# A change to a kernel

A Trainium2 kernel in raw Bass. Each change is traced through the code before it is run; then its result is given, and at the end why.

## The inputs

From the reference program:

~~~python
D_MODEL = 1024
BATCH = 1
SEQ = 256
DEPTH = 2
HEAD_DIM = 64
ROPE_DIM = HEAD_DIM // 4
ROPE_THETA = 500000.0
NORM_EPS = 1e-6
Q_BLOCK = 128
A_HEADS = D_MODEL // 128
A_WIDTH = A_HEADS * HEAD_DIM
A_PATTERNS = ((128, 1), (512, 4), (2048, 16))
B_WIDTH = D_MODEL - A_WIDTH
B_GROUP = 16
B_GROUPS = B_WIDTH // B_GROUP
B_STATE = 64
DT_MIN = 1e-3
DT_MAX = 1e-1
C_HEADS = D_MODEL // HEAD_DIM
C_NOPE = HEAD_DIM - ROPE_DIM
C_VDIM = HEAD_DIM
C_LATENT = D_MODEL // 4
IDX_HEADS = 8
IDX_DIM = 64
TOPK_MAX = 256
C_SPLITS = (C_HEADS * ROPE_DIM, C_HEADS * C_NOPE, C_LATENT, ROPE_DIM, IDX_HEADS * IDX_DIM, IDX_DIM)
C_IN = sum(C_SPLITS) + IDX_HEADS
FF_DENSE = ((8 * D_MODEL // 3 + 127) // 128) * 128
N_EXPERTS = 8
TOP_K_EXPERTS = 2
FF_EXPERT = 7 * D_MODEL // 2
kernel_name = 'hybrid_dilated_s5_dsa_moe_adaln'
~~~

The reference program's inputs, by name, type and shape:

~~~text
x: float32 [1, 256, 1024]
c: float32 [1, 1024]
w_ada: float32 [2, 1024, 6144]
b_ada: float32 [2, 6144]
g_mix: float32 [2, 1024]
g_ffn: float32 [2, 1024]
g_final: float32 [1024]
e_w_in: float32 [1, 1024, 2048]
e_w_out: float32 [1, 1024, 1024]
s5_a_re: float32 [1, 32, 64]
s5_a_im: float32 [1, 32, 64]
s5_log_dt: float32 [1, 32]
s5_b_re: float32 [1, 32, 64, 16]
s5_b_im: float32 [1, 32, 64, 16]
s5_c_re: float32 [1, 32, 16, 64]
s5_c_im: float32 [1, 32, 16, 64]
s5_d: float32 [1, 32, 16]
s5_w_glu: float32 [1, 512, 512]
s5_b_glu: float32 [1, 512]
ff_w_gate: float32 [1, 1024, 2816]
ff_w_up: float32 [1, 1024, 2816]
ff_w_down: float32 [1, 2816, 1024]
o_w_in: float32 [1, 1024, 1880]
o_w_out: float32 [1, 1024, 1024]
mla_g_kv: float32 [1, 256]
mla_w_uk: float32 [1, 256, 16, 48]
mla_w_uv: float32 [1, 256, 16, 64]
moe_w_router: float32 [1, 1024, 8]
moe_b_router: float32 [1, 8]
moe_w_gate: float32 [1, 8, 1024, 3584]
moe_w_up: float32 [1, 8, 1024, 3584]
moe_w_down: float32 [1, 8, 3584, 1024]
~~~

## The kernel

This version passes the check below. Parts that the changes do not touch are left out, as marked.

~~~python
import numpy as np
from contextlib import ExitStack
import concourse.bass as bass
from concourse import mybir
F32 = mybir.dt.float32
F32R = mybir.dt.float32r
U32 = mybir.dt.uint32
I32 = mybir.dt.int32
ALU = mybir.AluOpType
ACT = mybir.ActivationFunctionType
AX = mybir.AxisListType
P = 128
D = 1024
S = 256
NT = S // P
KD = D // P
# ... lines 17 to 35 left out
E = 8
# ... lines 37 to 40 left out
NCI = 4
# ... lines 42 to 50 left out
OVER = P
NLEV = 8
TWO_PI = (6.28125, 0.0019353071693331, 1.0253131677018246e-11)
C_ID, C_ONE, C_TRI = 0, P, 2 * P
# ... lines 55 to 61 left out
C_HM = C_SIN + NT * HALF
C_TOK = C_HM + 2
C_SEL = C_TOK + 2
NC = C_SEL + 1
# ... lines 66 to 94 left out
class Steps:
    def __init__(self, eng, sem):
        self.eng, self.sem, self.n = eng, sem, 0
# ... lines 98 to 102 left out
    def wait(self):
        if self.reg is None:
            self.eng.wait_ge(self.sem, self.n)
        else:
            self.eng.wait_ge(self.sem, self.reg * self.per + self.n)
    def enter(self, reg, first, per):
        self.reg, self.per, self.at = reg, per, self.n
        self.n -= first * per
    def leave(self, first, turns):
        assert self.n + first * self.per == self.at + self.per, (self.n, self.at, self.per)
        self.n = self.at + turns * self.per
        self.reg = None
def trunk(nc, A, out):
    ctx = ExitStack()
    with ctx:
        def sb(name, shape, dt=F32):
            return ctx.enter_context(nc.sbuf_tensor(name, shape, dt))
        def sem(name):
            return ctx.enter_context(nc.semaphore(name))
        cst = sb("cst", [P, NC])
# ... lines 123 to 127 left out
        bias_rows = sb("bias_rows", [P, P])
# ... lines 129 to 134 left out
        w_r = sb("w_r", [P, KD, E])
        b_r = sb("b_r", [P, E])
        g_kv = sb("g_kv", [P, 2])
        top_i = sb("top_i", [P, NT, E], U32)
        job_tab = sb("job_tab", [P, 3 * E], I32)
        AT_UT, AT_ADA, AT_WIDE, AT_WORK = 0, KD * S, KD * S + 6 * D, KD * S + 6 * D + 2 * SLOT
# ... lines 141 to 144 left out
        uT = at("uT", AT_UT, [P, KD, S])
# ... lines 146 to 151 left out
        ps = [ctx.enter_context(nc.psum_tensor(f"ps{i}", [P, 512], F32)) for i in range(8)]
        ident = cst[:, C_ID:C_ID + P]
        ones = cst[:, C_ONE:C_ONE + P]
        tri = cst[:, C_TRI:C_TRI + P]
        sel_col = cst[:, C_SEL:C_SEL + 1]
        def iota(n):
            return cst[:, C_IOTA:C_IOTA + n]
# ... lines 159 to 236 left out
        late_in = sem("late_in")
# ... lines 238 to 242 left out
        dve_steps, act_steps, pool_steps = sem("dve_steps"), sem("act_steps"), sem("pool_steps")
# ... lines 244 to 251 left out
        uT_ready = sem("uT_ready")
        mix_out_done = sem("mix_out_done")
        out_stored = sem("out_stored")
        tables_ready = sem("tables_ready")
# ... lines 256 to 268 left out
        router_done = sem("router_done")
        gap_ready = sem("gap_ready")
        gap_exp = sem("gap_exp")
        member_ready = sem("member_ready")
        pos_done = sem("pos_done")
        sel_ready = sem("sel_ready")
# ... lines 275 to 281 left out
        e_ready = sem("e_ready")
# ... lines 283 to 339 left out
        mid_e = cst[:, C_CNT:C_CNT + 512]
        sel = cst[:, C_ONE:C_ONE + NT * P].rearrange("p (t s) -> p t s", t=NT)
        selT = at("selT", AT_WORK + W3.at, [P, S], F32R)
        W3.take(S)
        info = W3.take(NT, 2)
        slot_info = W3.take(2)
        cur = W3.take(NT, 2)
        lg = W3.take(NT, E)
        top = W3.take(NT, E)
        rt = bias_rows[:, 0:NT * 48].rearrange("p (t i) -> p t i", t=NT)
# ... lines 350 to 355 stand in the diff
        stream = []
        fills = [0] * NS1
        users = {"weights": 0, "ada": 0, "split": 0}
        last = [None] * NS1
# ... lines 360 to 393 left out
        def ff_pieces(kind, b, slot, n=FW):
            if kind in ("gate", "up"):
                return [(block_ap(slot, KD, n), kp(A["ff_w_" + kind][0])[:, :, bass.ds(b * FW, n)])]
            return [(block_ap(slot, n // P, D), kp(A["ff_w_down"][0, bass.ds(b * FW, n), :]))]
        FFK = ("gate", "down", "up")
        ff_slot = {k: (n_item[0] + j) % NS0 for k, j in (("gate", 0), ("up", 1), ("down", 3))}
# ... lines 400 to 402 left out
        ff_first = ff_static(("gate", "up"), 0)
# ... lines 404 to 451 left out
        moe_c0 = users["split"]
        moe_fill0 = list(fills)
        moe_items = [("gate", 0), ("up", 0)]
        for b in range(1, MB):
            moe_items += [("gate", b), ("up", b), ("down", b - 1)]
# ... lines 457 to 466 left out
        def moe_chunk(slot, c):
# ... lines 468 to 516 left out
        def _(sp):
            def load(entry):
                slot, pieces, before = entry
                if before is not None:
                    sp.wait_ge(used[before[0]], before[1])
                for dst, src in pieces:
                    sp.dma_start(dst, src).then_inc(fill[slot], 16)
            def small(name, src):
                at_, n = rows_at[name]
                sp.dma_start(vec_rows[at_:at_ + n, :], src.rearrange("o (k p) -> (o k) p", p=P)).then_inc(rows_in, 16)
# ... lines 527 to 530 left out
            sp.dma_start(bias_rows[0:BROWS, :], A["b_ada"].rearrange("l (k p) -> (l k) p", p=P)).then_inc(bias_in, 16)
            for e in static_before[:n_first]:
                load(e)
            sp.dma_start(cst[:, P:C_COS], A["consts"][:, P:C_COS]).then_inc(tables_in, 16)
            for e in static_before[n_first:]:
                load(e)
            def ff_load(k, b, n=FW):
                pieces = ff_pieces("down", b - 1, ff_slot[k]) if k == "down" else ff_pieces(k, b, ff_slot[k], n)
                for dst, src in pieces:
                    sp.dma_start(dst, src).then_inc(fill[ff_slot[k]], 16)
            for k in FFK:
                sp.wait_ge(used[ff_last1[k][0]], ff_last1[k][1])
# ... lines 543 to 545 left out
            with sp.Fori(0, FB - 3) as i:
                for k in FFK:
                    sp.wait_ge(lo_ready, i * CB + (ff_chunks1 + ff_chunk[k] + NCI))
                    ff_load(k, i + 2)
            for k in FFK:
                sp.wait_ge(lo_ready, (FB - 3) * CB + (ff_chunks1 + ff_chunk[k] + NCI))
# ... lines 552 to 554 left out
            def moe_load(m, e):
                kind, b = moe_items[m]
                s = m % NS1
                if kind == "down":
                    src = A["moe_w_down"][0, bass.ds(e, 1), b * 512:(b + 1) * 512, :]
                    sp.dma_start(block_ap(s, 4, D), src.rearrange("e (k p) n -> p (e k) n", p=P)).then_inc(fill[s], 16)
                else:
                    src = A["moe_w_" + kind][0, bass.ds(e, 1), :, b * 512:(b + 1) * 512]
                    sp.dma_start(block_ap(s, KD, 512), src.rearrange("e (k p) n -> p (e k) n", p=P)).then_inc(fill[s], 16)
# ... lines 564 to 570 stand in the diff
                sp.wait_ge(lo_ready, e * CE + (moe_c0 + NCI * (m - NS1 + 1)))
            with sp.Fori(0, E - 1) as e:
                for m in range(NS1, NI):
                    moe_wait(m, e)
# ... lines 575 to 581 left out
            sp.wait_ge(tables_ready, 1)
            with sp.If(sp.value_load(job_tab[0:1, 2 * E:2 * E + 1], min_val=0, max_val=E) > 0):
                with sp.Fori(0, E) as e:
                    n_e = sp.value_load(job_tab[0:1, bass.ds(e, 1)], min_val=0, max_val=S)
                    with sp.If(n_e > OVER):
                        job = sp.value_load(job_tab[0:1, bass.ds(e + E, 1)], min_val=E, max_val=2 * E)
# ... lines 588 to 590 left out
            for t in range(NT):
                sp.wait_ge(y_final, t + 1)
                sp.dma_start(out_tok[:, t, :], final_y[:, t, :]).then_inc(out_stored, 16)
            sp.wait_ge(out_stored, 16 * NT)
        @block.gpsimd
        def _(pool):
            step = Steps(pool, pool_steps)
            par = lambda i: s5_p[:, i, :]
            def mul(o, a, b):
                step.wait()
                return step(nc.gpsimd.tensor_tensor(o, a, b, ALU.mult))
            def add(o, a, b):
                step.wait()
                return step(nc.gpsimd.tensor_tensor(o, a, b, ALU.add))
            def sub(o, a, b):
                step.wait()
                return step(nc.gpsimd.tensor_tensor(o, a, b, ALU.subtract))
            def affine(o, a, m, b):
                step.wait()
                return step(nc.gpsimd.tensor_scalar(o, a, m, b, ALU.mult, ALU.add))
            with nc.allow_non_contiguous_dma(reason="small parameters"):
                pool.dma_start(w_r[:, :, :], A["moe_w_router"][0].rearrange("(k p) e -> p k e", p=P)).then_inc(late_in, 16)
                pool.dma_start(b_r[:, :], A["moe_b_router"].broadcast_to([P, E])).then_inc(late_in, 16)
# ... lines 614 to 624 left out
            step.wait()
            nc.gpsimd.tensor_tensor(par(DEN), par(DEN), par(T2), ALU.add).then_inc(s5_den, 1)
            pool.wait_ge(cs_ready, 1)
            def power(n):
# ... lines 629 to 633 left out
                step.wait()
                nc.gpsimd.tensor_scalar(powers[:, n + 1, 1, :], par(T2), 2.0, 0.0, ALU.mult, ALU.add).then_inc(powers_ready, 1)
# ... lines 636 to 641 left out
            for i, (x, y, op) in enumerate(((0, 1, ALU.subtract), (1, 0, ALU.add))):
                mul(s5_t, f(FI), b_in[:, y, :, :])
                mul(b_bar[:, i, :, :], f(FR), b_in[:, x, :, :])
                step.wait()
# ... lines 646 to 661 left out
            pool.dma_start(gate_row[:, 0, :], A["g_final"].unsqueeze(0).broadcast_to([P, D])).then_inc(late_in, 16)
        @block.tensor
        def _(pe):
            mm = nc.tensor.matmul
# ... lines 666 to 705 left out
            def gate_of(i, part, bank):
                pe.wait_ge(part_ready, i + 1)
                mm(ps[bank][:, :], sel_col.broadcast_to([P, P]), part, start=True, stop=True).then_inc(mod_summed, 1)
# ... lines 709 to 760 left out
            mm(ps[6][:, 0:G_S5], row_one, row_dt, start=True, stop=True).then_inc(dt_ready, 1)
# ... lines 762 to 1028 left out
            def logits(pr):
# ... lines 1030 to 1033 left out
                for t in range(NT):
                    for i in range(2):
                        r = slice(HD * i, HD * i + HD)
                        w = mm(ps[2 + i][:, KOFF[t]:KOFF[t] + KEYS[t]], qiT[r, pr, t * P:(t + 1) * P], kiT[r, 0:KEYS[t]],
# ... lines 1038 to 1059 left out
            for i in range(4):
                t, half = i // 2, i % 2
                for k in range(2):
                    w = mm(ps[4 + i][:, 0:384], ckvT[:, k, t * P:(t + 1) * P], uk_ap[:, k, half * 384:(half + 1) * 384],
# ... lines 1064 to 1068 left out
            for i in range(4):
                t, half = i // 2, i % 2
                for k in range(2):
                    w = mm(ps[i][:, :], ckvT[:, k, t * P:(t + 1) * P], uv_ap[:, k, half * 512:(half + 1) * 512],
# ... lines 1073 to 1118 left out
            def o_out_part(n, t):
                ap, got = o_out[n]
                arrived(got)
                for k in range(KD):
                    w = mm(ps[4 + 2 * n + t][:, :], ctxT[:, k, t * P:(t + 1) * P], ap[:, k, :], start=k == 0, stop=k == KD - 1)
                w.then_inc(mix_out_done, 1)
            def router(t):
                pe.wait_ge(uT_ready, 40 + KD * (t + 1))
                for k in range(KD):
                    w = mm(ps[4][:, t * E:(t + 1) * E], uT[:, k, t * P:(t + 1) * P], w_r[:, k, :],
                           start=k == 0, stop=k == KD - 1)
                    release(w)
                return w
            pe.wait_ge(gate_ready, 6)
            o_out_part(0, 0)
            o_out_part(1, 0)
            o_out_part(0, 1)
# ... lines 1136 to 1153 stand in the diff
                        o = ps[6 + bank][:, k * P:(k + 1) * P]
                        d = slice((4 * bank + k) * P, (4 * bank + k + 1) * P)
# ... lines 1156 to 1161 stand in the diff
            eh = lambda k, t: e_hi[:, k, :]
            el = lambda k, t: e_lo[:, k, :]
            UF = FB * NT
            def expert(job, g, gather_next):
                def unit(b):
                    return job * MB + (UF + b)
                def chunks(kind, b):
# ... lines 1169 to 1174 stand in the diff
                    pe.wait_ge(mid_ready, unit(b) + 1)
                    for i in range(4):
                        w = tr(ps[2][:, i * P:(i + 1) * P], mid_e[:, i * P:(i + 1) * P])
                    w.then_inc(midT_done, 1)
                def down(b, cs=range(NCI)):
                    pe.wait_ge(midT_ready, unit(b) + 1)
                    for c in cs:
                        pe.wait_ge(lo_ready, chunks("down", b) + (c + 1))
                        for half in range(2):
                            n = slice(half * 512, (half + 1) * 512)
# ... lines 1185 to 1191 stand in the diff
                    if b == 0:
                        pe.wait_ge(mid_ready, unit(0))
                    if b == 1:
                        pe.wait_ge(selT_ready, job + 1)
# ... lines 1196 to 1205 left out
                    if b == 3 and gather_next:
                        pe.wait_ge(scatter_added, job * 4 + 4)
                        gather(g + 1)
# ... lines 1209 to 1211 left out
                down(MB - 1)
            def scatter(t, banks):
                for half in range(2):
                    n = slice(half * 512, (half + 1) * 512)
# ... lines 1216 to 1222 stand in the diff
            n_over = pe.value_load(job_tab[0:1, 2 * E:2 * E + 1], min_val=0, max_val=E)
            with pe.If(n_over > 0):
                with pe.Fori(0, E) as e:
                    n_e = pe.value_load(job_tab[0:1, bass.ds(e, 1)], min_val=0, max_val=S)
                    with pe.If(n_e > OVER):
                        job = pe.value_load(job_tab[0:1, bass.ds(e + E, 1)], min_val=E, max_val=2 * E)
                        pe.wait_ge(scatter_added, job * 4)
                        gather(job + 1)
                        expert(job, job + 1, False)
# ... lines 1232 to 1236 left out
        def _(act):
# ... lines 1238 to 1251 left out
            act.dma_start(cst[:, C_COS:], A["consts"][:, C_COS:]).then_inc(consts_in, 16)
# ... lines 1253 to 1270 left out
            def pads():
                act.wait_ge(s5_in, 16 * 4)
                act.wait_ge(consts_in, 16)
                for i in range(2):
                    for g in range(2):
                        fn(c_pad[:, i, :, g * P_S5:(g + 1) * P_S5], c_in[:, i, :, :], ACT.Copy,
                           scale=cst[:, C_HM + g:C_HM + g + 1]).then_inc(s5_pads, 1)
# ... lines 1278 to 1297 left out
            def rms(src, junk, width, t):
                step(fn(junk, src, ACT.Square, accum_out=stat[:, t:t + 1]))
                step.wait()
# ... lines 1301 to 1314 left out
            def norm_first_out():
                act.wait_ge(mod_ready, 1)
                for k in (0, 1, 4, 5):
                    act.wait_ge(hnT_done, k // 2 + 1)
                    fn(uT[:, k, :], ps[k // 2][:, (k % 2) * S:(k % 2 + 1) * S], ACT.Identity, scale=mod_a[:, 0, k:k + 1],
# ... lines 1320 to 1327 left out
            def norm_hi(n, t):
                norm_out(n, t, 4)
                act.wait_ge(uT_ready, KD * (2 * n + t))
                for half in range(2):
                    ks, ts = slice(4 * half, 4 * half + 4), slice(t * P, (t + 1) * P)
                    fn(x_hi[:, ks, ts], uT[:, ks, ts], ACT.Copy).then_inc(x_hi_ready, 1)
# ... lines 1334 to 1422 left out
            def item_high(q, slot, value, chunk, chunks=range(NCI)):
                arrived(slot, value)
                for c in chunks:
                    high(q + c, c, *chunk(slot, c))
# ... lines 1427 to 1454 left out
            with act.Fori(0, FB - 2) as i:
# ... lines 1456 to 1460 left out
            item_high(ff_last["down"][2], *ff_last["down"][:2], ff_half_chunk)
            roots()
            def o_high(it, chunks=range(NCI)):
                n, (slot, value, q) = it
                item_high(q, slot, value, ff_chunk_of(n), chunks)
# ... lines 1466 to 1546 left out
                if pair:
                    head_out(n - 1, ctxT, pair - 1)
            head_out(A_HEADS + C_HEADS - 1, ctxT, C_HEADS // 2 - 1)
            roots()
            for t in range(NT):
# ... lines 1552 to 1573 stand in the diff
                              job * (16 * PER) + (moe_fill0[m % NS1] + 16 * (m // NS1 + 1)), moe_chunk, cs)
                def silu_of(b):
                    act.wait_ge(chunk_done, job * CE + (moe_c0 + NCI * (moe_at["gate", b] + 1)))
                    act.wait_ge(midT_done, job * MB + (UF + b))
                    fn(mid_e[:, :], ps[0][:, :], ACT.Silu).then_inc(silu_done, 1)
                def midT_high_of(b):
# ... lines 1580 to 1589 stand in the diff
                        convert("up", b, (2, 3))
                        y_high(job, 1)
                    else:
                        convert("up", b)
                    if b == 4 and gather_next:
                        slots_in(g + 1)
                    if b:
                        midT_high_of(b - 1)
                        convert("down", b - 1, (0, 1))
                        silu_of(b)
                        convert("down", b - 1, (2, 3))
                convert("down", MB - 1, (0,))
                midT_high_of(MB - 1)
                convert("down", MB - 1, (1,))
                if gather_next:
                    act.wait_ge(chunk_done, job * CE + (moe_c0 + NCI * (moe_at["up", MB - 1] + 1)))
                    slots_high(g + 1)
                convert("down", MB - 1, (2, 3))
            def y_high(job, half):
# ... lines 1609 to 1617 stand in the diff
            with act.If(n_over > 0):
                with act.Fori(0, E) as e:
                    n_e = act.value_load(job_tab[0:1, bass.ds(e, 1)], min_val=0, max_val=S)
                    with act.If(n_e > OVER):
                        job = act.value_load(job_tab[0:1, bass.ds(e + E, 1)], min_val=E, max_val=2 * E)
                        slots_in(job + 1)
                        slots_high(job + 1)
                        expert(job, job + 1, False)
# ... lines 1626 to 1629 left out
        def _(dve):
# ... lines 1631 to 1633 left out
            def chained(ins):
                step(ins)
                step.wait()
            V.memset(row_one, 1.0)
            V.memset(eps[:, :], EPS).then_inc(eps_ready, 1)
            def columns(i, layer, summed, bank):
# ... lines 1640 to 1642 left out
                V.scalar_tensor_tensor(mod_a[:, i, :], m[:, 1, :], 1.0, g_col[:, 2 * i + layer, :], ALU.add,
                                       ALU.mult).then_inc(mod_ready, 1)
            def low(q, c, src, n=P):
                dve.wait_ge(hi_ready, q + 1)
                f = src.free_size()
                V.tensor_tensor(w_lo[0:n, c, 0:f], src, w_hi[0:n, c, 0:f].bitcast(F32), ALU.subtract).then_inc(lo_ready, 1)
            def item_low(q, slot, chunk, chunks=range(NCI)):
                for c in chunks:
                    low(q + c, c, *chunk(slot, c))
# ... lines 1652 to 1657 left out
            def norm_first_out():
                for k in (2, 3, 6, 7):
                    dve.wait_ge(hnT_done, k // 2 + 1)
                    V.tensor_scalar(uT[:, k, :], ps[k // 2][:, (k % 2) * S:(k % 2 + 1) * S], mod_a[:, 0, k:k + 1],
                                    mod_b[:, 0, k:k + 1], ALU.mult, ALU.add).then_inc(uT_ready, 1)
            def norm_out(n, t, base=0):
                m = n % 2
                dve.wait_ge(hnT_done, 4 * n + 2 * t + 2)
                for k in range(4, KD):
                    V.tensor_scalar(uT[:, k, t * P:(t + 1) * P], ps[base + 2 * t + 1][:, (k - 4) * P:(k - 3) * P],
                                    mod_a[:, m, k:k + 1], mod_b[:, m, k:k + 1], ALU.mult, ALU.add).then_inc(uT_ready, 1)
            def norm_split(n, t):
                norm_out(n, t, 4)
                for half in range(2):
                    dve.wait_ge(x_hi_ready, 4 * (n - 1) + 2 * t + half + 1)
                    ks, ts = slice(4 * half, 4 * half + 4), slice(t * P, (t + 1) * P)
                    V.tensor_tensor(x_lo[:, ks, ts], uT[:, ks, ts], x_hi[:, ks, ts].bitcast(F32), ALU.subtract).then_inc(x_ready, 1)
            def rope(dst, src, t, n, sem_):
# ... lines 1676 to 1679 left out
                chained(V.tensor_tensor(dst[:, :, 0:HALF], a, b, ALU.subtract))
                step(V.tensor_tensor(a, x2, cos(t, n), ALU.mult))
                chained(V.tensor_tensor(b, x1, sin(t, n), ALU.mult))
                V.tensor_tensor(dst[:, :, HALF:ROPE], a, b, ALU.add).then_inc(sem_, 1)
            def heads(ap, n):
                return ap.rearrange("p (h d) -> p h d", h=n)
            def mask_max(n, neg):
# ... lines 1687 to 1690 left out
                for t in range(NT):
                    c = slice(KOFF[t], KOFF[t] + KEYS[t])
                    step(V.tensor_tensor_reduce(out=sm[:, q, c], in0=ps[n % 2][:, c], in1=neg[:, c], scale=1.0, scalar=NEG,
                                                op0=ALU.add, op1=ALU.max, accum_out=stat[:, 6 + 2 * q + t:7 + 2 * q + t]))
                step.wait()
                V.tensor_scalar(stat[:, 12 + 2 * q:14 + 2 * q], stat[:, 6 + 2 * q:8 + 2 * q], -SC, None,
                                ALU.mult).then_inc(max_ready, 1)
            def weights_sum(n, l1):
# ... lines 1699 to 1701 left out
                if not l1:
                    for t in range(NT):
                        x = sm[:, q, KOFF[t]:KOFF[t] + KEYS[t]]
                        c = cst[:, C_CNT + KOFF[t]:C_CNT + KOFF[t] + KEYS[t]]
                        step(V.tensor_tensor_reduce(out=x, in0=x, in1=c, scale=1.0, scalar=0.0, op0=ALU.mult, op1=ALU.add,
                                                    accum_out=den[:, t:t + 1]))
                    step.wait()
                V.reciprocal(rden, den).then_inc(rden_ready, 1)
            def residual(t, gates, m, banks, base=None):
                dve.wait_ge(gate_ready, gates)
                for n in range(2):
# ... lines 1713 to 1717 left out
                    V.tensor_tensor(x, x, y, ALU.add).then_inc(h_ready, 1)
# ... lines 1719 to 1722 left out
            V.tensor_scalar(par(KK), par(ANG), 1 / (2 * np.pi), ROUND, ALU.mult, ALU.add).then_inc(s5_x, 1)
# ... lines 1724 to 1736 left out
            V.tensor_scalar(powers[:, 0, 0, :], par(CS), -2.0, 1.0, ALU.mult, ALU.add).then_inc(cs_ready, 1)
# ... lines 1738 to 1789 left out
            def turn(j):
# ... lines 1791 to 1795 left out
                step.wait()
# ... lines 1797 to 1799 left out
                V.tensor_tensor(s5_v[:, 1, :], bu[:, 1, :], rotB[:, 0, :], ALU.subtract).then_inc(bu_used, 1)
                step.wait()
# ... lines 1802 to 1812 left out
            def y_before_gelu(t):
                dve.wait_ge(y_part_done, 4 * t + 4)
                V.scalar_tensor_tensor(s5_y[:, t, :], s_inT[:, t, :], s5_d[:, t:t + 1], ps[7][:, (t % 2) * S:(t % 2 + 1) * S],
                                       ALU.mult, ALU.add).then_inc(y_pre, 1)
# ... lines 1817 to 1854 left out
            def midT_low(u0, w=FW):
                for t in range(NT):
                    dve.wait_ge(midT_hi_ready, u0 + t + 1)
                    V.tensor_tensor(mT_lo[:, t, 0:w // P, :], ps[2 + t][:, 0:w].rearrange("p (i t) -> p i t", t=P),
                                    mT_hi[:, t, 0:w // P, :].bitcast(F32), ALU.subtract).then_inc(midT_ready, 1)
# ... lines 1860 to 1875 left out
            def o_low(it, chunks=range(NCI)):
                n, (slot, _, q) = it
                item_low(q, slot, ff_chunk_of(n), chunks)
            def k_index(t):
# ... lines 1880 to 1885 left out
                step.wait()
# ... lines 1887 to 1901 left out
            def add_score(i):
                dve.wait_ge(relu_ready, i + 1)
                dve.wait_ge(ki_ready, 2)
                for t in range(NT):
# ... lines 1906 to 1909 left out
                    else:
                        w = V.scalar_tensor_tensor(score[:, c], sm[:, i % 2, c], wi, score[:, c], ALU.mult, ALU.add)
# ... lines 1912 to 1950 left out
            chained(V.tensor_tensor(score, score, cst[:, C_CB:C_CB + KW], ALU.add))
            for i in range(TOPK // 8):
                for t in range(NT):
                    step(V.max(top8[:, t, :], score[:, KOFF[t]:KOFF[t] + KEYS[t]]))
                step.wait()
# ... lines 1956 to 1958 left out
                step.wait()
            chained(V.tensor_scalar(selneg, score, NEG / 3, BIG, ALU.is_le, ALU.mult))
            chained(V.tensor_tensor(selneg, selneg, cst[:, C_CAU:C_CAU + KW], ALU.mult))
            chained(V.tensor_scalar(selneg, selneg, BIG, None, ALU.subtract))
# ... lines 1963 to 1972 left out
                    columns(1, 1, 16, 7)
            for t in range(NT):
                residual(t, 6, 0, (4 + t, 6 + t), 4)
                dve.wait_ge(h_ready, 8 + 2 * t + 2)
# ... lines 1977 to 2026 stand in the diff
                for t in range(NT):
                    step(V.tensor_scalar(cur[:, t, 0:1], possel[:, t, bass.ds(e, 1)], float(-P * rnd_), None, ALU.add))
                    step(V.tensor_copy(info[:, t, 1:2], comb[:, t, bass.ds(e, 1)]))
                step.wait()
                for t in range(NT):
                    w = V.tensor_scalar(sel[:, t, :], iota(P), cur[:, t, 0:1], None, ALU.is_equal)
# ... lines 2033 to 2040 stand in the diff
            def back(g, job):
# ... lines 2042 to 2048 stand in the diff
                def mids_of(b):
                    dve.wait_ge(chunk_done, job * CE + (moe_c0 + NCI * (moe_at["up", b] + 1)))
                    dve.wait_ge(silu_done, job * MB + (UF + b + 1))
                    V.tensor_tensor(mid_e[:, :], mid_e[:, :], ps[1][:, :], ALU.mult).then_inc(mid_ready, 1)
                def midT_low_of(b):
# ... lines 2054 to 2060 stand in the diff
                convert("up", 0, (2,))
                y_low(job, 0)
                convert("up", 0, (3,))
                for b in range(1, MB):
                    convert("gate", b, (0,))
# ... lines 2066 to 2068 left out
                    convert("gate", b, (1, 2, 3))
                    convert("up", b, (0, 1))
                    if b in (1, 2):
                        scattered(job, b - 1, 0, 6)
                    convert("up", b, (2,))
                    if b in (1, 2):
                        scattered(job, b - 1, 1, 7)
                    if b == 1 and gather_next:
                        select(e_next, g + 1, 0)
                    if b == 2:
                        back(g, job)
                    convert("up", b, (3,))
                    midT_low_of(b - 1)
                    if b < MB - 1:
                        convert("down", b - 1)
                convert("down", MB - 2, (0, 1))
                mids_of(MB - 1)
                convert("down", MB - 2, (2, 3))
                convert("down", MB - 1, (0,))
                midT_low_of(MB - 1)
                convert("down", MB - 1, (1,))
                if gather_next:
                    slots_low(g + 1)
                convert("down", MB - 1, (2, 3))
            dve.wait_ge(gate_ready, 8)
            def y_out(job, half):
                dve.wait_ge(chunk_done, job * CE + moe_c0)
# ... lines 2096 to 2099 left out
            def y_low(job, half):
                dve.wait_ge(y_hi_ready, job * 2 + (half + 1))
                n = slice(half * 512, (half + 1) * 512)
                V.tensor_tensor(y_lo[:, n], y_sb[:, n], y_hi[:, n].bitcast(F32), ALU.subtract).then_inc(y_lo_ready, 1)
            def scattered(job, t, half, bank):
# ... lines 2105 to 2121 stand in the diff
                    n_e = dve.value_load(job_tab[0:1, bass.ds(e, 1)], min_val=0, max_val=S)
                    with dve.If(n_e > OVER):
                        job = dve.value_load(job_tab[0:1, bass.ds(e + E, 1)], min_val=E, max_val=2 * E)
                        step.enter(job, E, 6)
                        select(e, job + 1, 1)
                        slots_low(job + 1)
                        expert(job, None, job + 1, False)
# ... lines 2129 to 2139 left out
            dve.wait_ge(late_in, 16 * 3)
# ... lines 2141 to 2149 left out
def kernel(**inputs):
# ... lines 2151 to 2154 left out
    for name in _INS:
        a = np.ascontiguousarray(inputs[name])
        arrays[f"in_{name}"] = a
        aps[name] = nc.dram_tensor(f"in_{name}", a.shape, mybir.dt.from_np(a.dtype), kind="ExternalInput").ap()
    consts = constants()
    arrays["in_consts"] = consts
    aps["consts"] = nc.dram_tensor("in_consts", consts.shape, F32, kind="ExternalInput").ap()
    out = nc.dram_tensor("out_0", (1, S, D), F32, kind="ExternalOutput").ap()
# ... lines 2163 to 2165 left out
~~~

## The check

Each version is built for the chip and then run in the instruction-level simulator with its race detector on. The run must end, and the outputs must be finite and agree with the reference within bounds. A version can fail by a data race, a semaphore race, a deadlock, NaN or inf, wrong values, a read of memory that it has not written, or a refusal by the build. The simulator fills memory that was never written with NaN and refuses most reads of bytes that still belong to an earlier tile.

## Change 1, to the kernel above

~~~diff
--- before.py
+++ after.py
@@ -350,6 +350,8 @@
         possel = W3.take(NT, E + 1)
         comb = W3.take(NT, E + 1)
         jobs = W3.take(3 * E)
+        one_e = bias_rows[:, NT * 48:NT * 48 + E]
+        info_first = sem("info_first")
         final_y = hn
         w_ada = A["w_ada"]
         kp = lambda ap: ap.rearrange("(k p) n -> p k n", p=P)
@@ -564,7 +566,7 @@
             for m in moe_order:
                 sp.wait_ge(used[moe_last0[m][0]], moe_last0[m][1])
                 moe_load(m, 0)
-            sp.wait_ge(router_done, 1)
+            sp.wait_ge(router_done, 2)
             for m in range(NS0, NS1):
                 moe_load(m, 0)
             def moe_wait(m, e):
@@ -1136,18 +1138,19 @@
             norm(3, 0)
             o_out_part(1, 1)
             pending[0] = 2
+            pe.wait_ge(late_in, 16 * 2)
+            router(0).then_inc(router_done, 1)
             norm(3, 1)
-            pe.wait_ge(late_in, 16 * 2)
-            router(0)
             router(1).then_inc(router_done, 1)
+            member = lambda t: rt[:, t, 16:24]
             pe.wait_ge(member_ready, 1)
-            member = lambda t: rt[:, t, 16:24]
             mm(ps[5][:, 0:E], tri, member(0), start=True, stop=True)
-            mm(ps[5][:, E:2 * E], tri, member(1), start=True, stop=False)
-            mm(ps[5][:, E:2 * E], ones, member(0), start=False, stop=True)
+            mm(ps[5][:, E:2 * E], ones, member(0), start=True, stop=False)
+            pe.wait_ge(member_ready, 2)
+            mm(ps[5][:, E:2 * E], tri, member(1), start=False, stop=True).then_inc(pos_done, 1)
             mm(ps[5][:, 2 * E:3 * E], ones, member(0), start=True, stop=False)
             mm(ps[5][:, 2 * E:3 * E], ones, member(1), start=False, stop=True).then_inc(pos_done, 1)
-            def gather(g):
+            def gather(g, first=False):
                 pe.wait_ge(sel_ready, g + 1)
                 for bank in range(2):
                     for k in range(4):
@@ -1156,6 +1159,8 @@
                         for t in range(NT):
                             w = mm(o, hn[:, t, d], sel[:, t, :], start=t == 0, stop=t == NT - 1)
                     w.then_inc(gather_done, 1)
+                if first:
+                    pe.wait_ge(info_first, 1)
                 for t in range(NT):
                     w = mm(ps[3][:, 0:2], sel[:, t, :], info[:, t, :], start=t == 0, stop=t == NT - 1)
                 w.then_inc(info_done, 1)
@@ -1169,6 +1174,8 @@
                     return job * CE + (moe_c0 + NCI * moe_at[kind, b])
                 def project(kind, b, bank):
                     for c in range(NCI):
+                        if kind == "gate" and b == 0 and c % 2 == 0:
+                            pe.wait_ge(e_ready, g * 2 + (c // 2 + 1))
                         chunk_mm(chunks(kind, b) + c, c, [ps[bank][:, :]], eh, el, (2 * c, 2 * c + 1), halves(512), 512,
                                  c == 0, c == NCI - 1)
                 def transposes(b):
@@ -1185,7 +1192,6 @@
                             w = mm3(ps[4 + half][:, :], eT_hi[:, b % 2, c, :], eT_lo[:, b % 2, c, :], w_hi[:, c, n], w_lo[:, c, n],
                                     b == 0 and c == 0, b == MB - 1 and c == NCI - 1)
                         w.then_inc(chunk_done, 1)
-                pe.wait_ge(e_ready, g * 2 + 2)
                 for b in range(MB):
                     pe.wait_ge(silu_done, unit(b))
                     project("gate", b, 0)
@@ -1216,7 +1222,7 @@
                     mm(ps[banks[half]][:, :], selT[:, t * P:(t + 1) * P], y_hi[:, n], start=True, stop=False)
                     mm(ps[banks[half]][:, :], selT[:, t * P:(t + 1) * P], y_lo[:, n], start=False,
                        stop=True).then_inc(scatter_done, 1)
-            gather(0)
+            gather(0, True)
             with pe.Fori(0, E) as e:
                 expert(e, e, True)
             pe.wait_ge(tables_ready, 1)
@@ -1552,22 +1558,23 @@
                 act.wait_ge(h_ready, 8 + 2 * t + 2)
                 rms(h[:, t, :], hn[:, t, :], D, t)
                 norm_out(3, t)
+            item_high(moe_c0, 0, moe_fill0[0] + 16, moe_chunk)
             act.wait_ge(gap_ready, 1)
             fn(rt[:, :, 40:41], rt[:, :, 41:42], ACT.Exp).then_inc(gap_exp, 1)
             fn(stat[:, 30:31], eps[:, 0:1], ACT.Silu)
             UF = FB * NT
-            def slots_in(g):
-                for i in range(2):
+            def slots_in(g, halves_=(0, 1)):
+                for i in halves_:
                     act.wait_ge(gather_done, g * 2 + (i + 1))
                     for k in range(4 * i, 4 * i + 4):
                         w = fn(x_e[:, k, :], ps[6 + i][:, (k % 4) * P:(k % 4 + 1) * P], ACT.Identity, scale=mod_a[:, 1, k:k + 1],
                                bias=mod_b[:, 1, k:k + 1])
                     w.then_inc(x_e_ready, 1)
-            def slots_high(g):
-                for i in range(2):
+            def slots_high(g, halves_=(0, 1)):
+                for i in halves_:
                     act.wait_ge(x_e_ready, g * 2 + (i + 1))
                     fn(e_hi[:, 4 * i:4 * i + 4, :], x_e[:, 4 * i:4 * i + 4, :], ACT.Copy).then_inc(e_hi_ready, 1)
-            def expert(job, g, gather_next):
+            def expert(job, g, gather_next, gate_made=False):
                 def convert(kind, b, cs=range(NCI)):
                     m = moe_at[kind, b]
                     item_high(job * CE + (moe_c0 + NCI * m), m % NS1,
@@ -1580,10 +1587,11 @@
                     act.wait_ge(midT_done, job * MB + (UF + b + 1))
                     fn(eT_hi[:, b % 2, :, :], ps[2][:, :].rearrange("p (i t) -> p i t", i=4), ACT.Copy).then_inc(midT_hi_ready, 1)
                 for b in range(MB):
-                    convert("gate", b, (0,))
-                    if b == 1:
-                        silu_of(0)
-                    convert("gate", b, (1, 2, 3))
+                    if b or not gate_made:
+                        convert("gate", b, (0,))
+                        if b == 1:
+                            silu_of(0)
+                        convert("gate", b, (1, 2, 3))
                     if b == 0:
                         convert("up", b, (0, 1))
                         y_high(job, 0)
@@ -1609,9 +1617,11 @@
                 act.wait_ge(y_sb_ready, job * 2 + (half + 1))
                 n = slice(half * 512, (half + 1) * 512)
                 fn(y_hi[:, n], y_sb[:, n], ACT.Copy).then_inc(y_hi_ready, 1)
-            slots_in(0)
-            slots_high(0)
-            with act.Fori(0, E) as e:
+            for i in range(2):
+                slots_in(0, (i,))
+                slots_high(0, (i,))
+            expert(0, 0, True, True)
+            with act.Fori(1, E) as e:
                 expert(e, e, True)
             act.wait_ge(tables_ready, 1)
             n_over = act.value_load(job_tab[0:1, 2 * E:2 * E + 1], min_val=0, max_val=E)
@@ -1977,50 +1987,56 @@
                 norm_scale(3, t, 9 + t)
                 dve.wait_ge(mod_ready, 4)
                 norm_out(3, t)
-            dve.wait_ge(router_done, 1)
-            for t in range(NT):
-                step(V.tensor_tensor(lg[:, t, :], ps[4][:, t * E:(t + 1) * E], b_r[:, :], ALU.add))
             step(V.memset(possel[:, :, E:E + 1], -1.0))
             step(V.memset(comb[:, :, E:E + 1], 0.0))
-            step.wait()
-            for t in range(NT):
-                step(V.max(top[:, t, :], lg[:, t, :]))
-            step.wait()
-            for t in range(NT):
-                step(V.max_index(top_i[:, t, :], top[:, t, :], lg[:, t, :]))
-            step.wait()
-            step(V.tensor_copy(rt[:, :, 24:26], top_i[:, :, 0:2]))
-            V.tensor_tensor(rt[:, :, 41:42], top[:, :, 1:2], top[:, :, 0:1], ALU.subtract).then_inc(gap_ready, 1)
-            step.wait()
-            for t in range(NT):
+            step(V.memset(one_e, 1.0))
+            for t in range(NT):
+                step(V.tensor_copy(info[:, t, 0:1], cst[:, C_TOK + t:C_TOK + t + 1]))
+            for t in range(NT):
+                dve.wait_ge(router_done, t + 1)
+                chained(V.tensor_tensor(lg[:, t, :], ps[4][:, t * E:(t + 1) * E], b_r[:, :], ALU.add))
+                chained(V.max(top[:, t, :], lg[:, t, :]))
+                chained(V.max_index(top_i[:, t, :], top[:, t, :], lg[:, t, :]))
+                chained(V.tensor_copy(rt[:, t, 24:26], top_i[:, t, 0:2]))
                 for i in range(2):
                     step(V.tensor_scalar(rt[:, t, 8 * i:8 * i + 8], iota(E), rt[:, t, 24 + i:25 + i], None, ALU.is_equal))
+                step.wait()
+                V.tensor_tensor(rt[:, t, 16:24], rt[:, t, 0:8], rt[:, t, 8:16], ALU.add).then_inc(member_ready, 1)
+            V.tensor_tensor(rt[:, :, 41:42], top[:, :, 1:2], top[:, :, 0:1], ALU.subtract).then_inc(gap_ready, 1)
+            dve.wait_ge(member_ready, 2)
+            dve.wait_ge(pos_done, 1)
+            for t in range(NT):
+                step(V.scalar_tensor_tensor(possel[:, t, 0:E], ps[5][:, t * E:(t + 1) * E], 1.0, rt[:, t, 16:24], ALU.add, ALU.mult))
             step.wait()
-            V.tensor_tensor(rt[:, :, 16:24], rt[:, :, 0:8], rt[:, :, 8:16], ALU.add).then_inc(member_ready, 1)
+            chained(V.tensor_scalar(possel[:, :, 0:E], possel[:, :, 0:E], -1.0, None, ALU.add))
+            dve.wait_ge(pos_done, 2)
+            for t in range(NT):
+                w = V.tensor_scalar(sel[:, t, :], iota(P), possel[:, t, 0:1], None, ALU.is_equal)
+                if t == 0:
+                    step(w)
+            w.then_inc(sel_ready, 1)
+            cnt, rnd, over = jobs[:, 0:E], jobs[:, E:2 * E], jobs[:, 2 * E:3 * E]
+            chained(V.tensor_copy(cnt, ps[5][:, 2 * E:3 * E]))
             dve.wait_ge(gap_exp, 1)
             chained(V.tensor_scalar(rt[:, :, 42:43], rt[:, :, 40:41], 1.0, None, ALU.add))
             chained(V.reciprocal(rt[:, :, 43:44], rt[:, :, 42:43]))
             chained(V.tensor_tensor(rt[:, :, 44:45], rt[:, :, 40:41], rt[:, :, 43:44], ALU.mult))
             for t in range(NT):
-                chained(V.tensor_scalar(comb[:, t, 0:E], rt[:, t, 0:8], rt[:, t, 43:44], None, ALU.mult))
-                chained(V.scalar_tensor_tensor(comb[:, t, 0:E], rt[:, t, 8:16], rt[:, t, 44:45], comb[:, t, 0:E], ALU.mult, ALU.add))
-            dve.wait_ge(pos_done, 1)
-            dve.wait_ge(member_ready, 1)
-            for t in range(NT):
-                chained(V.scalar_tensor_tensor(possel[:, t, 0:E], ps[5][:, t * E:(t + 1) * E], 1.0, rt[:, t, 16:24], ALU.add, ALU.mult))
-            chained(V.tensor_scalar(possel[:, :, 0:E], possel[:, :, 0:E], -1.0, None, ALU.add))
-            cnt, rnd, over = jobs[:, 0:E], jobs[:, E:2 * E], jobs[:, 2 * E:3 * E]
-            chained(V.tensor_copy(cnt, ps[5][:, 2 * E:3 * E]))
-            chained(V.tensor_scalar(over, cnt, OVER + 0.5, None, ALU.is_gt))
-            chained(V.tensor_tensor_scan(rnd, ones[:, 0:E], over, 0.0, ALU.mult, ALU.add))
-            step(V.tensor_copy(job_tab[:, 0:E], cnt))
-            step(V.tensor_copy(job_tab[:, 2 * E:2 * E + 1], rnd[:, E - 1:E]))
+                step(V.tensor_scalar(comb[:, t, 0:E], rt[:, t, 0:8], rt[:, t, 43:44], None, ALU.mult))
             step.wait()
-            chained(V.tensor_tensor(rnd, rnd, over, ALU.subtract))
-            chained(V.tensor_scalar(rnd, rnd, float(E), None, ALU.add))
-            V.tensor_copy(job_tab[:, E:2 * E], rnd).then_inc(tables_ready, 1)
-            for t in range(NT):
-                step(V.tensor_copy(info[:, t, 0:1], cst[:, C_TOK + t:C_TOK + t + 1]))
+            for t in range(NT):
+                step(V.scalar_tensor_tensor(comb[:, t, 0:E], rt[:, t, 8:16], rt[:, t, 44:45], comb[:, t, 0:E], ALU.mult, ALU.add))
+            step.wait()
+            V.tensor_copy(info[:, :, 1:2], comb[:, :, 0:1]).then_inc(info_first, 1)
+            def job_tables():
+                chained(V.tensor_scalar(over, cnt, OVER + 0.5, None, ALU.is_gt))
+                chained(V.tensor_tensor_scan(rnd, one_e, over, 0.0, ALU.mult, ALU.add))
+                step(V.tensor_copy(job_tab[:, 0:E], cnt))
+                step(V.tensor_copy(job_tab[:, 2 * E:2 * E + 1], rnd[:, E - 1:E]))
+                step.wait()
+                chained(V.tensor_tensor(rnd, rnd, over, ALU.subtract))
+                chained(V.tensor_scalar(rnd, rnd, float(E), None, ALU.add))
+                V.tensor_copy(job_tab[:, E:2 * E], rnd).then_inc(tables_ready, 1)
             UF = FB * NT
             def select(e, g, rnd_):
                 step.wait()
@@ -2033,8 +2049,8 @@
                     if t == 0:
                         step(w)
                 w.then_inc(sel_ready, 1)
-            def slots_low(g):
-                for i in range(2):
+            def slots_low(g, halves_=(0, 1)):
+                for i in halves_:
                     dve.wait_ge(e_hi_ready, g * 2 + (i + 1))
                     k = slice(4 * i, 4 * i + 4)
                     V.tensor_tensor(e_lo[:, k, :], x_e[:, k, :], e_hi[:, k, :].bitcast(F32), ALU.subtract).then_inc(e_ready, 1)
@@ -2042,7 +2058,7 @@
                 dve.wait_ge(info_done, g + 1)
                 chained(V.tensor_copy(slot_info, ps[3][:, 0:2]))
                 V.tensor_scalar(selT[:, :], iota(S), slot_info[:, 0:1], None, ALU.is_equal).then_inc(selT_ready, 1)
-            def expert(job, e_next, g, gather_next):
+            def expert(job, e_next, g, gather_next, gate_made=False):
                 def convert(kind, b, cs=range(NCI)):
                     m = moe_at[kind, b]
                     item_low(job * CE + (moe_c0 + NCI * m), m % NS1, moe_chunk, cs)
@@ -2054,7 +2070,8 @@
                     dve.wait_ge(midT_hi_ready, job * MB + (UF + b + 1))
                     V.tensor_tensor(eT_lo[:, b % 2, :, :], ps[2][:, :].rearrange("p (i t) -> p i t", i=4),
                                     eT_hi[:, b % 2, :, :].bitcast(F32), ALU.subtract).then_inc(midT_ready, 1)
-                convert("gate", 0)
+                if not gate_made:
+                    convert("gate", 0)
                 y_out(job, 0)
                 convert("up", 0, (0, 1))
                 y_out(job, 1)
@@ -2105,17 +2122,23 @@
                 dve.wait_ge(scatter_done, job * 4 + (2 * t + half + 1))
                 y = h[:, t, half * 512:(half + 1) * 512]
                 V.tensor_tensor(y, y, ps[bank][:, :], ALU.add).then_inc(scatter_added, 1)
+            gate_low = lambda *cs: item_low(moe_c0, 0, moe_chunk, cs)
+            gate_low(0, 1)
+            slots_low(0, (0,))
+            gate_low(2)
+            slots_low(0, (1,))
+            gate_low(3)
             step(V.memset(ps[4][:, :], 0.0))
             step(V.memset(ps[5][:, :], 0.0))
             step(V.memset(slot_info, 0.0))
             step.wait()
             V.tensor_scalar(selT[:, :], iota(S), slot_info[:, 0:1], None, ALU.is_equal).then_inc(selT_ready, 1)
-            select(0, 0, 0)
-            slots_low(0)
-            with dve.Fori(0, E) as e:
-                step.enter(e, 0, 6)
+            expert(0, 1, 0, True, True)
+            job_tables()
+            with dve.Fori(1, E) as e:
+                step.enter(e, 1, 6)
                 expert(e, e + 1, e, True)
-            step.leave(0, E)
+            step.leave(1, E - 1)
             n_over = dve.value_load(job_tab[0:1, 2 * E:2 * E + 1], min_val=0, max_val=E)
             with dve.If(n_over > 0):
                 with dve.Fori(0, E) as e:
~~~

### Trace

1. The hunks in diff order.
 - Setup: `one_e = bias_rows[:, 96:104]` and semaphore `info_first` are new.
 - SP: the wait on `router_done` goes from 1 to 2.
 - PE router: `router(0)` moves before `norm(3, 1)`, and each router call increments `router_done` (bank 4).
 - PE positions: bank 5 matmuls are reordered around `member_ready` 1 and 2; `pos_done` gains an earlier increment.
 - PE `gather`: takes `first` and waits on `info_first` before bank 3.
 - PE `project`: waits on `e_ready` per half.
 - ACT: gate 0 is converted early, slot helpers take halves, expert 0 is peeled, and the loop is `Fori(1, E)`.
 - DVE: routing runs per token tile, `sel` for expert 0 is made early, `job_tables` is deferred, expert 0 is peeled, and `step.enter(e, 1, 6)` is new.

2. `one_e`: `bias_rows` is 128 columns wide and `rt` takes 0:96, so 96:104 fits. `step(V.memset(one_e, 1.0))` writes it on DVE before the scan reads it, with many `step.wait` calls between. The replacement matters because `sel` starts at `C_ONE` and covers 256 columns, hence `ones` and `tri`. The first `sel` write follows `dve.wait_ge(pos_done, 2)`, after the last matmul reading either. Closed by that wait.

3. SP: loads into slots NS0 to NS1 may cover `uT`. PE increments `router_done` on `router(0)` and again on `router(1)`, so 2 means both finished reading `uT`. Closed.

4. Does `router(0)` write bank 4 over live data? `o_out_part(0, 0)` wrote bank 4, and `residual(0, 6, 0, (4, 6), 4)` names it. `pe.wait_ge(uT_ready, 48)` needs tile 0's `norm_out`, which follows that residual. Tile 1's normalisation cannot supply the count, since `norm(3, 1)` is now queued behind `router(0)`. `norm_out(3, t)` uses base 0, so banks 0 to 3. The write itself is ordered. The bodies of `release` and `pending` are left out.

5. Bank 4 again: may DVE read while PE writes? PE issues `router(0).then_inc(router_done, 1)`, `norm(3, 1)`, then `router(1)`, which writes `ps[4][:, 8:16]`. DVE, after `norm_out(3, 1)`, does `dve.wait_ge(router_done, t + 1)` with t=0: value 1, met by `router(0)` alone. It then reads `ps[4][:, 0:8]` into `lg`.
 `router(1)` waits for `uT_ready` 56. DVE's last increment towards it comes before the `lg` add, and ACT supplies the rest. Nothing makes PE wait for the `lg` read, and nothing makes the read wait for `router(1)`. The columns are disjoint, but both are on 128 partitions of bank 4. The Trainium skill's PSUM page says that a TensorE write and a VectorE read of one bank and quadrant collide even at disjoint columns. The old code waited once, after `router(1)`, before either read. This one stays open.

6. Bank 5: PE writes 0:8 with `tri, member(0)`, writes 8:16 with `ones, member(0)` and `start=True`, waits for `member_ready` 2, then adds `tri, member(1)` into 8:16 and increments `pos_done` to 1. The zero region is the whole bank, but 0:8 is complete by then, and 8:16 is the only open group. The 16:24 group starts after it. The sums are right.
 Timing is another matter. DVE does `dve.wait_ge(pos_done, 1)` and reads `ps[5][:, 0:8]`, then `ps[5][:, 8:16]`, in the two `scalar_tensor_tensor` instructions. Immediately after that increment PE issues two matmuls into `ps[5][:, 16:24]`, with no wait before them. The `pos_done` 2 wait on DVE comes only after both reads. Again it is a PE write and a DVE read of one bank with no ordering either way, and the two start from the same event. The old code's sole `pos_done` increment came after all the matmuls.

7. Does the first `gather` see initialised data? DVE writes `sel` tiles 0 and 1 and the second increments `sel_ready` to 1. `info` column 0 is written before the routing loop, and column 1 by the `tensor_copy` that increments `info_first`. PE waits for that before `ps[3]`. Closed by `pe.wait_ge(info_first, 1)`.

8. Is there a cycle through the early ACT conversion? `item_high(moe_c0, 0, moe_fill0[0] + 16, moe_chunk)` equals the loop formula at job 0, m=0. SP's slot 0 load precedes its `router_done` wait. `gap_exp` follows on ACT, `info_first` follows on DVE, then `gate_low(0, 1)`. The printed waits form no ring; the body of `high` is left out.

9. `e_ready`: gate chunk c uses rows 2c and 2c+1. Chunks 0 and 1 need rows 0 to 3, value 2g+1; chunks 2 and 3 need rows 4 to 7, value 2g+2. For g=0 DVE makes the first increment after low chunks 0 and 1, the second after chunk 2, then converts chunk 3. PE needs lows in that order too. Middle and last trips use `slots_low(g + 1)` with both halves. Closed by counting.

10. Step counts: `select` makes four steps plus one for `sel`, and `back` one, giving 6. With n = N on entry, `enter` leaves N-6, so trip e=1 waits on 6+N-6 = N, a middle trip e=4 on N+18 and e=7 on N+36. The body returns n to N; `leave(1, 7)` checks N+6 = N+6 and sets N+42. ACT and DVE each run expert 0 plus seven trips against PE's eight. `job_tables` reads `cnt`, which a `chained` copy took from bank 5 before that bank's memset. Closed by the assertion's arithmetic.

11. Weighing. Values, counts and initialisation close. Two accesses remain: bank 5, where DVE reads 0:16 beside PE's write of 16:24, and bank 4, where DVE reads 0:8 beside `router(1)`. Bank 4 comes first in program order; both lack any ordering edge whatever the timing. The forecast is a PSUM bank conflict reported as a data race. The remaining doubt is whether the detector works by bank or only by overlapping bytes.

Verdict before the run: it fails with a data race (chance of passing: 36 in 100).

### Result

The version failed with a data race.

~~~text
PsumBankConflict: PSUM bank conflict (core 0): PE WRITE(ps4) and the earlier DVE READ(ps4) both use PSUM bank 4, partitions 0-31, and nothing orders them: the earlier instruction is DVE instruction #705 and engine PE is only synchronized with DVE instructions through #699.
Prior Instruction I-8176 : DVE TensorTensor wait:S[router_done]>=1 out=[dt.float32@work_52_set+9482:[[9600, 128], [1, 8]]] in=[dt.float32@ps4_set:[[512, 128], [1, 8]], dt.float32@b_r_set:[[8, 128], [1, 8]]] op=AluOpType.add  update:S[dve_steps]++1
Current Instruction I-2977 :  PE Matmult wait:S[uT_ready]>=56 out=[dt.float32@ps4_set+8:[[512, 128], [1, 8]]] in=[dt.float32@w_r_set:[[64, 128], [1, 8]], dt.float32@uT_49_set+128:[[2048, 128], [1, 128]]] start_tensor_calc=True stop_tensor_calc=False tile_size=(128, 128) tile_position=(0, 0) 
~~~

## Trying a fix

Step 5 found it: DVE #705 is tile 0's `lg` add, the PE write at `ps4_set+8` is `router(1)`, and PE knows DVE only through #699. Step 6's bank 5 overlap is the same slip. Separate free banks cure both and keep the overlap.

~~~diff
--- before.py
+++ after.py
@@ -1128,5 +1128,5 @@
                 pe.wait_ge(uT_ready, 40 + KD * (t + 1))
                 for k in range(KD):
-                    w = mm(ps[4][:, t * E:(t + 1) * E], uT[:, k, t * P:(t + 1) * P], w_r[:, k, :],
+                    w = mm(ps[4 * (1 - t)][:, t * E:(t + 1) * E], uT[:, k, t * P:(t + 1) * P], w_r[:, k, :],
                            start=k == 0, stop=k == KD - 1)
                     release(w)
@@ -1149,6 +1149,6 @@
             pe.wait_ge(member_ready, 2)
             mm(ps[5][:, E:2 * E], tri, member(1), start=False, stop=True).then_inc(pos_done, 1)
-            mm(ps[5][:, 2 * E:3 * E], ones, member(0), start=True, stop=False)
-            mm(ps[5][:, 2 * E:3 * E], ones, member(1), start=False, stop=True).then_inc(pos_done, 1)
+            mm(ps[1][:, 2 * E:3 * E], ones, member(0), start=True, stop=False)
+            mm(ps[1][:, 2 * E:3 * E], ones, member(1), start=False, stop=True).then_inc(pos_done, 1)
             def gather(g, first=False):
                 pe.wait_ge(sel_ready, g + 1)
@@ -1995,5 +1995,5 @@
             for t in range(NT):
                 dve.wait_ge(router_done, t + 1)
-                chained(V.tensor_tensor(lg[:, t, :], ps[4][:, t * E:(t + 1) * E], b_r[:, :], ALU.add))
+                chained(V.tensor_tensor(lg[:, t, :], ps[4 * (1 - t)][:, t * E:(t + 1) * E], b_r[:, :], ALU.add))
                 chained(V.max(top[:, t, :], lg[:, t, :]))
                 chained(V.max_index(top_i[:, t, :], top[:, t, :], lg[:, t, :]))
@@ -2017,5 +2017,5 @@
             w.then_inc(sel_ready, 1)
             cnt, rnd, over = jobs[:, 0:E], jobs[:, E:2 * E], jobs[:, 2 * E:3 * E]
-            chained(V.tensor_copy(cnt, ps[5][:, 2 * E:3 * E]))
+            chained(V.tensor_copy(cnt, ps[1][:, 2 * E:3 * E]))
             dve.wait_ge(gap_exp, 1)
             chained(V.tensor_scalar(rt[:, :, 42:43], rt[:, :, 40:41], 1.0, None, ALU.add))
~~~

Banks 0 and 1 held tile 0's normalisation; `uT_ready` 56 shows ACT and DVE have read both before `router(1)` or the counts write them. Expert 0 reuses them only after `e_ready`, which follows the `lg` add and the `cnt` copy on DVE. No count changes. What remains is a second fault of the change in the early conversion or peeled expert, where bodies are left out. Chance of passing: 77 in 100.

The patched version passed the check.

The run confirms that the version passes with the routers in `ps[4]` and `ps[0]` and the counts in `ps[1]`; it was not run on a chip. The patch cures the fault, adds no wait and gives up no overlap. That bank 0 is free rests partly on ACT's left-out `norm_out`. For bank 5, `dve.wait_ge(pos_done, 2)` before the reads would also order them. No run tested the count hunk alone.

## Why change 1 failed

The rule is the message's own: two engines that use one PSUM bank and the same partitions need an order, whichever columns they touch. The Trainium skill's PSUM page agrees. Before the change a single `router_done` increment, after `router(1)`, preceded both `lg` reads.

A run on a chip can go wrong: that page measures a TensorE write against a VectorE access colliding even at disjoint columns when they overlap in time. Whether they overlap here is not run.

The trace in hindsight. The forecast was right, and by the reported pair: step 5 decided it. The result settles step 11's doubt: the detector goes by bank, since it refused disjoint columns. Step 6's bank 5 pair is real in the printed code, but the message does not name it; the patched version lacks it. Step 8 rested partly on left-out lines (`moe_order`, `high`); step 4 noted `release` and `pending` as left out, and step 3 said only that loads "may cover" `uT`. The patched version keeps the early conversion, the peeled expert and the step counts, and it passed the check.

To carry over. When one semaphore increment after several matmuls is split so that a reader starts earlier, check that the matmuls still to come are ordered against the read, or write another PSUM bank or another 32-partition quadrant than the one being read; disjoint columns do not separate them.
